# A change to a kernel

A Trainium2 kernel in raw Bass. Each change is traced through the code before it is run; then its result is given, and at the end why.

## The inputs

From the reference program:

~~~python
D_MODEL = 1024
BATCH = 1
SEQ = 256
DEPTH = 2
MEM_LEN = 256
N_EVEN = (DEPTH + 1) // 2
N_ODD = DEPTH // 2
D_FF = 2816
NORM_EPS = 1e-6
ATTN_BLOCK = 128
RET_HEADS = 4
RET_DK = 128
RET_DV = 128
RET_CHUNK = 128
RET_ROPE_BASE = 10000.0
SSM_HEADS = 8
SSM_HEAD_DIM = 64
SSM_D_INNER = SSM_HEADS * SSM_HEAD_DIM
SSM_D_STATE = 64
SSM_GROUPS = 2
SSM_CONV = 4
SSM_CHUNK = 128
SSM_CONV_DIM = SSM_D_INNER + 2 * SSM_GROUPS * SSM_D_STATE
EVEN_SPLITS = (RET_HEADS * RET_DK, RET_HEADS * RET_DK, RET_HEADS * RET_DV, RET_HEADS * RET_DV, SSM_D_INNER, SSM_CONV_DIM, SSM_HEADS)
EVEN_IN = sum(EVEN_SPLITS)
EVEN_MIX = RET_HEADS * RET_DV + SSM_D_INNER
NSA_HEADS = 8
NSA_KV_HEADS = 2
NSA_HEAD_DIM = 64
NSA_CMP_BLOCK = 32
NSA_CMP_STRIDE = 16
NSA_CMP_HIDDEN = 256
NSA_SEL_BLOCK = 64
NSA_TOPN = 16
NSA_WINDOW = 512
NSA_SEL_QBLOCK = 64
NSA_FORCE_SCORE = 1e6
SWA_HEADS = 8
SWA_KV_HEADS = 2
SWA_HEAD_DIM = 64
SWA_WINDOW = 128
ODD_IN = sum(ODD_SPLITS)
XATTN_HEADS = 4
~~~

The reference program's inputs, by name, type and shape:

~~~text
x: float32 [1, 256, 1024]
mem: float32 [1, 256, 1024]
norm_w: float32 [2, 4, 1024]
final_norm_w: float32 [1024]
mem_norm_w: float32 [1024]
ffn_w_gate: float32 [2, 2, 1024, 2816]
ffn_w_up: float32 [2, 2, 1024, 2816]
ffn_w_down: float32 [2, 2, 2816, 1024]
xattn_wq: float32 [2, 1024, 1024]
xattn_wkv: float32 [2, 1024, 2048]
xattn_wo: float32 [2, 1024, 1024]
even_w_in: float32 [1, 1024, 3336]
even_w_out: float32 [1, 1024, 1024]
ssm_conv_w: float32 [1, 4, 768]
ssm_conv_b: float32 [1, 768]
ssm_dt_bias: float32 [1, 8]
ssm_a_log: float32 [1, 8]
ssm_d: float32 [1, 8]
ssm_norm_w: float32 [1, 512]
odd_w_in: float32 [1, 1024, 2072]
odd_w_out: float32 [1, 1024, 1024]
nsa_cmp_pe: float32 [1, 2, 32, 64]
nsa_cmp_w1: float32 [1, 2, 2048, 256]
nsa_cmp_w2: float32 [1, 2, 256, 64]
swa_sinks: float32 [1, 8]
~~~

## The kernel

This version passes the check below. Parts that the changes do not touch are left out, as marked.

~~~python
from contextlib import ExitStack
import numpy as np
import concourse.bass as bass
from concourse import mybir
F32 = mybir.dt.float32
F32R = mybir.dt.float32r
BF16 = mybir.dt.bfloat16
ALU = mybir.AluOpType
ACT = mybir.ActivationFunctionType
AX = mybir.AxisListType
P = 128
SEQ, MEM, D = 256, 256, 1024
# ... lines 13 to 15 left out
CW = 256
FJ = DFF // CW
CHUNK = KT * CW
EPS = 1e-6
RING = 3
WARM = 13
BIG = 1e30
RET_H, DK = 4, 128
# ... lines 24 to 27 left out
HD, NH = 64, 8
N_CMP, CMP_STRIDE, CMP_BLK = 15, 16, 32
CMP_PAIRS = CMP_BLK // 2
# ... lines 31 to 41 left out
def shape_constants():
# ... lines 43 to 45 left out
        at, w = CONSTS[name]
# ... lines 47 to 64 left out
    for par in range(2):
        pick[2 * np.arange(P // 2) + par, par, np.arange(P // 2)] = 1
    put("pick", pick)
    pair = np.zeros((P, 32))
# ... lines 69 to 87 left out
    at, n = {}, 0
# ... lines 89 to 118 left out
def build(nc, d, out):
    at, n_chunks = chunk_plan()
    ctx = ExitStack()
    with ctx:
# ... lines 123 to 128 left out
        ps = ctx.enter_context(nc.psum_tensor("ps", [P, 8, 512], F32))
# ... lines 130 to 137 left out
        raw = sb("raw", [P, RING, CHUNK])
        w_hi = sb("w_hi", [P, RING, CHUNK], F32R)
        w_lo = sb("w_lo", [P, RING, CHUNK], F32R)
# ... lines 141 to 163 left out
        w2 = sb("w2", [P, 2, 2, HD])
        pe_pairs = sb("pe_pairs", [P, 2, CMP_PAIRS])
        ssm_nw = sb("ssm_nw", [P, SSM_IN])
        def part(at_, shape):
            size = int(np.prod(shape))
            assert at_ + size <= ARENA, (at_, shape)
            v = arena[:, at_:at_ + size]
            if len(shape) == 1:
                return v
            names = "abcde"[:len(shape)]
            sizes = {k: s for k, s in zip(names[1:], shape[1:])}
            return v.rearrange(f"p ({' '.join(names)}) -> p {' '.join(names)}", **sizes)
# ... lines 176 to 183 left out
        def mask(name):
            a, w = MASKS[name]
            return masks[:, a:a + w]
# ... lines 187 to 190 left out
        raw_in = [sem(f"raw_in{i}") for i in range(RING)]
# ... lines 192 to 247 left out
        def w_view(ap):
            return ap.rearrange("(k p) c -> p k c", p=P)
        def pieces_of(name):
            kind = name[0]
            if kind == "even":
                s = name[1]
                col = {"q": 0, "k": 512, "v": 1024, "g": 1536, "z": 2048, "x": 2560}[s[0]] + CW * int(s[1])
                return [(("k", CW), w_view(d["even_w_in"][0][:, col:col + CW]))]
# ... lines 256 to 264 stand in the diff
                kv, half = name[1] // 2, name[1] % 2
                return [(("k", CW), d["nsa_cmp_w1"][0, kv].rearrange("(k p) c -> p k c", p=P)
                         [:, 8 * half:8 * half + 8, :])]
            layer, i = name[1], name[2]
            if kind == "kv":
                return [(("k", CW), w_view(d["xattn_wkv"][layer][:, i * CW:(i + 1) * CW]))]
            if kind == "wq":
                return [(("k", CW), w_view(d["xattn_wq"][layer][:, i * CW:(i + 1) * CW]))]
            src = d["xattn_wo"][layer] if kind == "wo" else d["even_w_out" if layer == 0 else "odd_w_out"][0]
            return [(("k", D), src[2 * P * i:2 * P * (i + 1), :].rearrange("(k p) c -> p k c", p=P))]
        order = sorted((v, k) for k, v in at.items() if k[0] != "ffn")
        named = {v: k for v, k in order}
        pieces = [len(pieces_of(named[n])) if n in named else 1 for n in range(n_chunks)]
        def landed(n):
# ... lines 279 to 288 stand in the diff
        g_act = part(0, [512])
        gu = part(512, [512])
        gate_lo, gate, up_lo, up = (part(1024 + 512 * i, [2, SEQ]) for i in range(4))
        squares_out = part(3072, [TT, 2, 512])
        rstd_row = part(6144, [SEQ])
        gu_hi, gu_lo, gu_hi_last, gu_lo_last = (
            arena_r[:, i * 512:(i + 1) * 512].rearrange("p (k c) -> p k c", k=2) for i in range(4))
        class Even:
# ... lines 297 to 307 left out
            kT = part(7552, [TT, RET_H, P])
# ... lines 309 to 337 left out
                     "seg_mm", "seg_exp", "mt_done", "xdt_done", "xdtd_done", "qk_T", "qkT_done",
                     "kz_done", "ret_s_mm", "s_done", "st_mm", "st_done", "ret_kv_mm", "kvs_done",
                     "y_mm", "yoff_mm", "y_read", "o_mm", "o_read", "dx_done", "y_sq", "o_sq", "o_ssq",
                     "y_rstd", "o_rstd", "mix_done", "y_ready"):
            even_sems[name] = sem("e_" + name)
        es = even_sems
# ... lines 344 to 361 stand in the diff
            gT = part(9216, [SEQ])
            pT = [part(9728, [3, 4, P]), part(4096, [3, 4, P])]
            small = part(11264, [120])
            gates = small[:, 0:48]
            nmax, rs, fac, es = ([part(11384 + 16 * j, [8]), part(11392 + 16 * j, [8])] for j in range(4))
            cmax = small[:, 80:96]
            csum = small[:, 96:112]
            nmax2 = small[:, 112:120]
        od = Odd
        os_ = {name: sem("o_" + name) for name in (
            "read", "gate_mm", "gT_done", "gate_T", "gates_done", "zeros_set", "hr_done", "hid_T",
            "pick_mm", "xc_done", "xc_hi_done", "xc_lo_done",
            "hid_done", "c2_mm", "c2_read", "cs_mm", "cs_in", "cs_exp", "pc_done", "pc_T", "pcT_done",
            "s_mm", "nmax_done", "p_exp", "p_done", "p_T", "pT_act", "pT_dve", "pv_mm")}
        class Cross:
            q = part(0, [KT, SEQ])
            p = part(2048, [XH, TT, MEM])
            pT = part(4096, [XH, 2, SEQ])
            small = part(6400, [32])
            nmax = small[:, 0:8]
            rs = small[:, 8:16]
            fac = small[:, 16:24]
        cr = Cross
        xs_ = {name: sem("x_" + name) for name in (
            "q_read", "s_mm", "nmax", "p_exp", "p_done", "p_T", "pT_done", "pv_mm")}
        KV_BANK = [(4, 3, 3, 5, 6, 5, 7, 4), (4, 4, 4, 3, 3, 3, 3, 4)]
# ... lines 388 to 390 left out
        OT_BASE = {"cross0": 0, "odd": 4, "cross1": 8}
        UNITS = [(0, 0), (1, 0), (0, 1), (1, 1), (2, 0), (2, 1)]
        PV_AFTER = [1, 3, 4, 5]
        PV_BANK = [7, 7, 7, 0]
# ... lines 395 to 397 left out
        def small_loads():
            rows = [d["ssm_dt_bias"][0], d["ssm_a_log"][0], d["ssm_d"][0], d["swa_sinks"][0]]
            w_in = {"dt": d["even_w_in"][0][:, EVEN_IN - SSM_H:EVEN_IN], "gate": d["odd_w_in"][0][:, 1280:1304]}
            loads = [(consts[:, P:CONST_W], d["consts"][:, P:]), (masks_f, d["masks"]),
                     (small_w[:, DT_AT:GATE_AT].rearrange("p (k c) -> p k c", k=KT), w_view(w_in["dt"])),
                     (small_w[:, GATE_AT:GATE_AT + KT * 3 * NH].rearrange("p (k c) -> p k c", k=KT),
                      w_view(w_in["gate"])),
                     (w2[:, 0, :, :], d["nsa_cmp_w2"][0, 0].rearrange("(t p) c -> p t c", p=P)),
                     (w2[:, 1, :, :], d["nsa_cmp_w2"][0, 1].rearrange("(t p) c -> p t c", p=P)),
                     (ssm_nw[:, :], d["ssm_norm_w"][0].partition_broadcast(P))]
            loads += [(head_rows[:, i, :], r.partition_broadcast(P)) for i, r in enumerate(rows)]
# ... lines 409 to 418 left out
        def _(sp):
            def load(n, dst_view, src):
                if n >= RING:
                    sp.wait_ge(lo_done, n - RING + 1)
                sp.dma_start(dst_view, src).then_inc(raw_in[n % RING], 16)
            def named_chunks(first, last):
                for n in range(first, last):
# ... lines 426 to 433 stand in the diff
                            for w in ("ffn_w_gate", "ffn_w_up"))
                down = d["ffn_w_down"][layer, which].rearrange("(j k p) c -> j p k c", k=2, p=P)
                if first:
                    for kh in range(2):
                        ks = slice(4 * kh, 4 * kh + 4)
                        sp.dma_start(turned_raw[:, ks, :], d["xT"][:, ks, :]).then_inc(xT_in[kh], 16)
                        sp.dma_start(slot_k(base, CW)[:, ks, :], gate[0][:, ks, :])\
                          .then_inc(raw_in[0] if kh else first_in, 16)
                else:
                    load(base, slot_k(base, CW), gate[0])
                load(base + 1, slot_k(base + 1, CW), up[0])
                def turn(j):
                    for c, (w, width, row) in enumerate(((gate, CW, j + 1), (up, CW, j + 1), (down, D, j))):
                        n = base + 2 + c
                        if not (first and isinstance(j, int) and j == 0 and c == 0):
                            sp.wait_ge(lo_done, j * 3 + (n - RING + 1))
                        sp.dma_start(slot_k(n, width),
                                     w[bass.ds(row, 1)].rearrange("a p k c -> (a p) k c"))\
                          .then_inc(raw_in[n % RING], 16)
                        if first and isinstance(j, int) and j + c == 0:
                            for t in range(TT):
                                sp.dma_start(x[:, t, :], d["x"][0, t * P:(t + 1) * P, :]).then_inc(x_in[t], 16)
                if first:
                    turn(0)
                    turn(1)
                    sp.dma_start(mem_rows, d["mem"][0].rearrange("(t p) c -> p t c", p=P)).then_inc(mem_in, 16)
                    sp.wait_ge(start_done, KT)
                    sp.dma_start(turned_raw, d["memT"][:, :, :]).then_inc(memT_in, 16)
                    tables = small_loads()
                    for j in range(2, 6):
                        turn(j)
                        for dst, src in tables[3 * (j - 2):3 * (j - 1)]:
                            sp.dma_start(dst, src).then_inc(small_in, 16)
                    for j, (a, b) in ((6, (0, 4)), (7, (4, 7))):
                        turn(j)
                        with nc.allow_non_contiguous_dma(reason="a few KB of per-channel columns"):
                            for dst, src in strided_loads()[a:b]:
                                sp.dma_start(dst, src).then_inc(small_in, 16)
                with sp.Fori(8 if first else 0, FJ - 1) as j:
                    turn(j)
                n = base + FFN_CHUNKS - 1
                load(n, slot_k(n, D), down[FJ - 1])
# ... lines 476 to 482 left out
            for t, h in BLOCKS[:3]:
                sp.wait_ge(xn_done, 2 * t + h + 1)
                hs = slice(h * 512, (h + 1) * 512)
                sp.dma_start(out[0, t * P:(t + 1) * P, hs], xn[:, t, hs]).then_inc(out_sent, 16)
            sp.wait_ge(out_sent, 2 * 16 * TT)
        @block.scalar
        def _(act):
# ... lines 490 to 494 left out
            def hi_upto(limit):
                for n in range(made[0], min(limit, n_chunks)):
                    act.wait_ge(raw_in[n % RING], landed(n))
                    if n >= RING:
                        act.wait_ge(chunks_used, n - RING + 1)
# ... lines 500 to 511 left out
            def evac_hi(w, dst, tiles=(0, 1)):
                for t in tiles:
                    for kh in range(2):
                        act.wait_ge(transposed, 4 * w + 2 * t + kh + 1)
                        nc.scalar.activation(dst[:, 4 * kh:4 * kh + 4, t * P:(t + 1) * P],
                                             ps[:, 2 * t + kh, :].rearrange("p (k c) -> p k c", c=P),
                                             ACT.Copy).then_inc(hT_hi_done, 1)
# ... lines 519 to 529 left out
            def start():
# ... lines 531 to 535 left out
                act.wait_ge(raw_in[0], landed(0))
                nc.scalar.activation(w_hi[:, 0, CHUNK // 2:], raw[:, 0, CHUNK // 2:], ACT.Copy).then_inc(hi_done, 1)
                made[0] = 1
            def row_copy(v, bank):
                act.wait_ge(row_mm, nth(v) + 1)
                nc.scalar.activation(rstd_row, ps[:, bank, 0:SEQ], ACT.Copy).then_inc(row_read, 1)
            def norm(layer, i):
# ... lines 543 to 548 left out
                if v == 2:
                    act.wait_ge(mem_row_mm, 1)
                    nc.scalar.activation(mem_row[:, :], ps[:, 5, 0:MEM], ACT.Copy).then_inc(mem_row_done, 1)
# ... lines 552 to 563 left out
            def ffn(layer, which):
                f, base = 2 * layer + which, at["ffn", layer, which]
                def gate_out(j, used):
# ... lines 567 to 569 left out
                    nc.scalar.activation(gate_lo, ps[:, 0:2, SEQ:], ACT.Copy).then_inc(gate_copied, 1)
# ... lines 571 to 575 left out
                def up_out(j, used):
# ... lines 577 to 579 left out
                    nc.scalar.activation(up_lo, ps[:, 2:4, SEQ:], ACT.Copy).then_inc(up_copied, 1)
                def hidden(count, dst):
                    act.wait_ge(mult_done, count)
                    nc.scalar.activation(dst, gu.rearrange("p (k c) -> p k c", k=2),
                                         ACT.Copy).then_inc(gu_hi_done, 1)
                def turn(j, between=lambda c: None):
                    def split(m):
                        act.wait_ge(raw_in[m % RING], (j - 1) * 16 + landed(m))
                        act.wait_ge(chunks_used, (j - 1) * 3 + (m - RING + 1))
                        nc.scalar.activation(w_hi[:, m % RING, :], raw[:, m % RING, :], ACT.Copy).then_inc(hi_done, 1)
# ... lines 590 to 635 left out
            def cross(layer):
                u = 4 * layer
                wq, wo = at["wq", layer, 0], at["wo", layer, 0]
                def exponentials(h):
                    act.wait_ge(xs_["nmax"], u + h + 1)
                    for t in range(TT):
                        nc.scalar.activation(cr.p[:, h, t, :], ps[:, 4 + h, t * MEM:(t + 1) * MEM],
                                             ACT.Exp, bias=cr.nmax[:, 2 * h + t:2 * h + t + 1],
                                             accum_out=cr.rs[:, 2 * h + t:2 * h + t + 1]).then_inc(xs_["p_exp"], 1)
# ... lines 645 to 656 left out
                for h in range(XH):
                    act.wait_ge(xs_["pv_mm"], u + h + 1)
                    nc.scalar.activation(hT_hi[:, 2 * h:2 * h + 2, :],
                                         ps[:, h, :].rearrange("p (a c) -> p a c", a=2),
                                         ACT.Copy).then_inc(oT_hi_done, 1)
# ... lines 662 to 664 left out
            def probs_out(u, h):
                act.wait_ge(xs_["p_T"], u + h + 1)
                nc.scalar.activation(cr.pT[:, h, :, :], ps[:, (3, 1, 2, 3)[h], :].rearrange("p (a c) -> p a c", a=2),
                                     ACT.Copy).then_inc(xs_["pT_done"], 1)
            def even():
# ... lines 670 to 690 left out
                for t in range(TT):
                    act.wait_ge(es["xs_T"], t + 1)
                    nc.scalar.activation(ev.xh[:, t, :, :], ps[:, 4 + t, :].rearrange("p (h c) -> p h c", h=SSM_H),
                                         ACT.Copy).then_inc(es["xh_done"], 1)
                act.wait_ge(es["xs_T"], 3)
                nc.scalar.activation(ev.b_tok, ps[:, 3, 0:P], ACT.Copy).then_inc(es["xh_done"], 1)
# ... lines 697 to 711 left out
                for i, dst in enumerate((ev.qT, ev.kT)):
                    for t in range(TT):
                        act.wait_ge(es["qk_T"], 2 * i + t + 1)
                        nc.scalar.activation(dst[:, t, :, :], ps[:, 4 + 2 * i + t, :].rearrange("p (a c) -> p a c", a=4),
                                             ACT.Copy).then_inc(es["qkT_done"], 1)
# ... lines 717 to 721 left out
                nc.scalar.activation(ev.sT, ps[:, 6, :], ACT.Copy).then_inc(es["st_done"], 1)
                kv_chunk(0, 1)
                act.wait_ge(es["ret_kv_mm"], 1)
                nc.scalar.activation(ev.kv, ps[:, 6, :].rearrange("p (a c) -> p a c", a=4),
                                     ACT.Copy).then_inc(es["kvs_done"], 1)
# ... lines 727 to 740 left out
            def tokens_out(dst, bank, func):
                for t in range(TT):
                    ins = nc.scalar.activation(dst[:, t, :], ps[:, bank, t * CW:(t + 1) * CW], func,
# ... lines 744 to 749 left out
            def odd():
                def weights_read(b):
                    act.wait_ge(os_["pc_T"], b + 1)
                    nc.scalar.activation(od.pcT[0:N_CMP, 2 * b:2 * b + 2, :],
                                         ps[0:N_CMP, 7, :].rearrange("p (h c) -> p h c", h=2),
                                         ACT.Copy).then_inc(os_["pcT_done"], 1)
                def hidden_turned(kv):
                    act.wait_ge(os_["hid_T"], kv + 1)
                    nc.scalar.activation(od.hid[:, kv, :, :],
                                         ps[:, 4 + kv, 0:64].rearrange("p (q c) -> p q c", q=2)[:, :, 0:2 * N_CMP],
                                         ACT.Silu).then_inc(os_["hid_done"], 1)
                act.wait_ge(os_["gate_mm"], 1)
                nc.scalar.activation(od.gT[0:3 * NH, :], ps[0:3 * NH, 3, 0:SEQ], ACT.Copy).then_inc(os_["gT_done"], 1)
                for c, name in enumerate(ODD_ORDER):
                    if c == 0:
                        act.wait_ge(chunks_used, at["odd", name] + 1)
                        row_copy(6, 6)
                    hi_upto(at["odd", name] + 4)
# ... lines 768 to 774 left out
                        ins.then_inc(os_["gates_done"], 1)
                    if c == 3:
                        act.wait_ge(os_["xc_done"], 1)
                        nc.scalar.activation(od.xc_hi, od.xc.rearrange("p k i g n -> p (k i) (g n)"), ACT.Copy)\
                          .then_inc(os_["xc_hi_done"], 1)
                for kv, name in enumerate(("qs1", "a")):
# ... lines 781 to 796 stand in the diff
                unit_exp(0, 0)
                unit_exp(0, 1)
                act.wait_ge(os_["c2_mm"], 2)
                nc.scalar.activation(od.vc[0:N_CMP, :, :], ps[0:N_CMP, 7, 64:192].rearrange("p (g c) -> p g c", g=2),
                                     ACT.Copy).then_inc(os_["c2_read"], 1)
                act.wait_ge(os_["cs_in"], 1)
                nc.scalar.activation(od.pc, od.pc, ACT.Exp).then_inc(os_["cs_exp"], 1)
                kv_chunk(1, CS_FILL)
                for u in range(6):
                    if u < 5:
                        unit_exp(u + 1, 0)
                    for b in range(2):
                        act.wait_ge(os_["p_T"], 3 * u + b + 1)
                        if b == 0 and u >= 2:
                            act.wait_ge(os_["pv_mm"], pv_before(u))
                        nc.scalar.activation(od.pT[u % 2][:, b, :, :], ps[:, 4 + b, :].rearrange("p (h c) -> p h c", h=4),
                                             ACT.Copy).then_inc(os_["pT_act"], 1)
# ... lines 814 to 821 left out
                    if u in PV_AFTER:
                        r = PV_AFTER.index(u)
                        act.wait_ge(os_["pv_mm"], r + 1)
                        nc.scalar.activation(hT_hi[:, 2 * r:2 * r + 2, :],
                                             ps[:, PV_BANK[r], :].rearrange("p (a c) -> p a c", a=2),
                                             ACT.Copy).then_inc(oT_hi_done, 1)
            def unit_exp(u, t):
                i = u % 2
                act.wait_ge(os_["nmax_done"], 2 * u + t + 1)
                if u >= 2 and t == 0:
                    act.wait_ge(os_["p_T"], 3 * (u - 1))
                for h in range(4):
# ... lines 834 to 840 stand in the diff
                if u >= 4 and t:
                    ins = nc.scalar.activation(od.es[i], od.es[i], ACT.Exp)
                ins.then_inc(os_["p_exp"], 1)
            def small_tables(c):
                if c == 0:
                    act.wait_ge(small_in, SMALL)
                    act.wait_ge(small_w_set, 1)
                    nc.scalar.activation(small_w_hi[:, 0:SMALL_W], small_w, ACT.Copy)
                elif c == 1:
                    nc.scalar.activation(masks[:, :], masks_f, ACT.Copy).then_inc(consts_made, 1)
# ... lines 851 to 866 left out
            odd()
# ... lines 868 to 875 left out
            nc.scalar.activation(xn[:, 1, 512:], xn[:, 1, 512:], ACT.Copy, scale=rstd[:, 1:2]).then_inc(last_scaled, 1)
# ... lines 877 to 879 left out
        def _(dve):
# ... lines 881 to 886 left out
            def lo_upto(limit):
                for n in range(made[0], min(limit, n_chunks)):
                    dve.wait_ge(hi_done, n + 1)
                    for hi, lo, src in parts_of(n):
                        ins = V.tensor_tensor(lo, src, hi.bitcast(F32), ALU.subtract)
                    ins.then_inc(lo_done, 1)
                    made[0] = n + 1
            def norm_rows():
                hs = slice(512, 1024)
                dve.wait_ge(norm_w_in, 16)
                dve.wait_ge(x_added, 4 * 8)
                V.tensor_tensor(xn[:, 1, hs], x[:, 1, hs], norm_w[:, hs], ALU.mult).then_inc(last_weighted, 1)
                for t, h in BLOCKS[:3]:
                    hs = slice(h * 512, (h + 1) * 512)
                    dve.wait_ge(rstd_done, 2 * 9 + t + 1)
                    dve.wait_ge(x_weighted, 2 * t + h + 1)
                    V.tensor_scalar(xn[:, t, hs], xn[:, t, hs], rstd[:, t:t + 1], None, ALU.mult).then_inc(xn_done, 1)
# ... lines 904 to 913 left out
            def turned_lo(v, hi, lo, ks, hi_sem, done):
# ... lines 915 to 918 left out
            def start():
                turned_lo(0, hT_hi, hT_lo, range(4), start_hi, start_done)
                dve.wait_ge(first_in, 16)
                V.tensor_copy(w_hi[:, 0, 0:CHUNK // 2], raw[:, 0, 0:CHUNK // 2]).then_inc(first_half_done, 1)
                turned_lo(0, hT_hi, hT_lo, range(4, KT), start_hi, start_done)
                dve.wait_ge(first_half_done, 1)
            def k_out(layer, i):
                dve.wait_ge(chunks_used, at["kv", layer, i] + 1)
                dve.wait_ge(mem_row_done, 1)
                V.tensor_tensor(keys(layer, i),
                                ps[:, KV_BANK[layer][i], :].rearrange("p (a c) -> p a c", a=2),
                                mem_row[:, :].unsqueeze(1).to_broadcast([P, 2, MEM]), ALU.mult).then_inc(k_read, 1)
            def evac_lo(w, hi, lo, tiles=(0, 1)):
                for t in tiles:
                    for kh in range(2):
                        dve.wait_ge(hT_hi_done, 2 * t + kh + 1)
                        ks, ts = slice(4 * kh, 4 * kh + 4), slice(t * P, (t + 1) * P)
                        V.tensor_tensor(lo[:, ks, ts], ps[:, 2 * t + kh, :].rearrange("p (k c) -> p k c", c=P),
                                        hi[:, ks, ts].bitcast(F32), ALU.subtract).then_inc(hT_done, 1)
# ... lines 938 to 957 left out
            def ffn(layer, which):
# ... lines 959 to 979 left out
                def turn(j, between=lambda c: None):
                    def split(m):
                        dve.wait_ge(hi_done, (j - 1) * 3 + (m + 1))
                        V.tensor_tensor(w_lo[:, m % RING, :], raw[:, m % RING, :],
                                        w_hi[:, m % RING, :].bitcast(F32), ALU.subtract).then_inc(lo_done, 1)
# ... lines 985 to 1028 left out
            def cross(layer):
                u = 4 * layer
                wq, wo = at["wq", layer, 0], at["wo", layer, 0]
                def maxima(h):
                    dve.wait_ge(xs_["s_mm"], u + h + 1)
                    V.tensor_reduce(cr.nmax[:, 2 * h:2 * h + 2], ps[:, 4 + h, :].rearrange("p (t c) -> p t c", t=2),
                                    axis=AX.X, op=ALU.max, negate=True).then_inc(xs_["nmax"], 1)
                def probabilities(h):
                    dve.wait_ge(xs_["p_exp"], 2 * (u + h + 1))
                    step(V.reciprocal(cr.fac[:, 2 * h:2 * h + 2], cr.rs[:, 2 * h:2 * h + 2]))
                    V.tensor_tensor(cr.p[:, h, :, :], cr.p[:, h, :, :],
                                    cr.fac[:, 2 * h:2 * h + 2].unsqueeze(2).to_broadcast([P, 2, MEM]),
                                    ALU.mult).then_inc(xs_["p_done"], 1)
# ... lines 1042 to 1063 left out
            def rotate(e, i):
# ... lines 1065 to 1068 left out
                pair = ps[:, e % 3, :].rearrange("p (t h i two) -> p t h i two", t=TT, h=2, two=2)
# ... lines 1070 to 1076 left out
            def even():
# ... lines 1078 to 1176 left out
                step(V.tensor_tensor(ev.o[:, 1, :, :], ps[:, 4, :].rearrange("p (h e) -> p h e", h=RET_H),
                                     const("xi").unsqueeze(2).to_broadcast([P, RET_H, P]), ALU.mult))
# ... lines 1179 to 1183 left out
                V.tensor_reduce(ev.osq.rearrange("p (t h) -> p t h", t=TT),
                                ev.mt[:, :, 0:4, :], axis=AX.X, op=ALU.add).then_inc(es["o_ssq"], 1)
# ... lines 1186 to 1192 left out
                for t in range(TT):
                    ins = V.tensor_tensor(ev.o[:, t, :, :], ev.o[:, t, :, :],
                                          ev.ors[:, 4 * t:4 * t + 4].unsqueeze(2).to_broadcast([P, RET_H, P]), ALU.mult)
# ... lines 1196 to 1203 left out
            def odd():
                def read(name, b):
                    n = at["odd", name]
                    dve.wait_ge(chunks_used, n + 1)
                    row = rstd_row.unsqueeze(1).to_broadcast([P, 2, SEQ])
                    if name[0] == "q":
                        dst = od.qn if name[1] == "n" else od.qs
                        m = 2 * int(name[2])
                        V.scalar_tensor_tensor(dst[:, m:m + 2, :], ps[:, b, :].rearrange("p (a c) -> p a c", a=2),
                                               HD ** -0.5, row, ALU.mult, ALU.mult).then_inc(os_["read"], 1)
                    elif name == "c":
                        for t in range(TT):
                            ins = V.tensor_scalar(od.kc[:, t, :], ps[:, b, t * CW:(t + 1) * CW], rstd[:, t:t + 1],
                                                  None, ALU.mult)
# ... lines 1218 to 1224 stand in the diff
                        ins.then_inc(os_["read"], 1)
                dve.wait_ge(row_read, nth(6) + 1)
                for c, name in enumerate(ODD_ORDER):
                    read(name, c % 3)
                    lo_upto(at["odd", name] + 4)
                    if c == 2:
# ... lines 1231 to 1237 left out
                lo_upto(at["odd", "qs1"] + 4)
                lo_upto(at["cmp", 1] + 4)
                read("a", 3)
                lo_upto(at["cmp", 3] + 3)
                maxima(0)
                probabilities(0)
                lo_upto(at["cmp", 3] + 4)
# ... lines 1245 to 1253 stand in the diff
                    ins = V.tensor_tensor(od.pc[:, t, :, :], od.pc[:, t, :, :],
                                          cb[:, t, :].unsqueeze(1).to_broadcast([P, NH, N_CMP]), ALU.add)
                step(ins)
                pcf = od.pc.rearrange("p t h n -> p (t h) n")
                step(V.tensor_reduce(od.cmax, pcf, axis=AX.X, op=ALU.max, negate=True))
                V.tensor_tensor(pcf, pcf, od.cmax.unsqueeze(2).to_broadcast([P, 16, N_CMP]), ALU.add)\
                 .then_inc(os_["cs_in"], 1)
                dve.wait_ge(os_["cs_exp"], 1)
                for t in range(TT):
                    ins = V.tensor_tensor(od.pc[:, t, :, :], od.pc[:, t, :, :],
                                          cm[:, t, :].unsqueeze(1).to_broadcast([P, NH, N_CMP]), ALU.mult)
                step(ins)
                step(V.tensor_reduce(od.csum, pcf, axis=AX.X, op=ALU.add))
# ... lines 1267 to 1270 left out
                V.tensor_tensor(pcf, pcf, od.csum.unsqueeze(2).to_broadcast([P, 16, N_CMP]), ALU.mult)\
                 .then_inc(os_["pc_done"], 1)
                k_out(1, CS_FILL)
                for u in range(6):
                    if u < 5:
                        maxima(u + 1)
                    dve.wait_ge(os_["p_T"], 3 * u + 3)
                    if u >= 2:
                        dve.wait_ge(os_["pv_mm"], pv_before(u))
                    V.tensor_copy(od.pT[u % 2][:, 2, :, :], ps[:, 6, :].rearrange("p (h c) -> p h c", h=4))\
                     .then_inc(os_["pT_dve"], 1)
# ... lines 1282 to 1287 left out
                    if u in PV_AFTER:
                        r = PV_AFTER.index(u)
                        oT_lo(OT_BASE["odd"] + r + 1, 2 * r, PV_BANK[r])
                add_residual(at["mixout", 1, 3], 1.0, ("norm", 1, 2))
            def maxima(u):
                a, g = UNITS[u]
# ... lines 1294 to 1303 stand in the diff
                        step(V.scalar_tensor_tensor(nm, sink, -1.0, od.nmax2[:, rows], ALU.mult, ALU.min))
                        ins = V.tensor_tensor(od.es[u % 2][:, rows], nm, sink, ALU.add)
                    ins.then_inc(os_["nmax_done"], 1)
            def probabilities(u):
                a, g = UNITS[u]
                i = u % 2
                fac = od.fac[i]
                dve.wait_ge(os_["p_exp"], 2 * u + 2)
# ... lines 1312 to 1318 left out
                for p, f, n in ((od.p0[i], fac[:, 0:4], P), (od.p1[i], fac[:, 4:8], SEQ)):
                    V.tensor_tensor(p, p, f.unsqueeze(2).to_broadcast([P, 4, n]), ALU.mult).then_inc(os_["p_done"], 1)
            def compress_in():
                dve.wait_ge(os_["pick_mm"], 1)
                for kv in range(2):
                    pairs = ps[:, 4, kv * 256:(kv + 1) * 256].rearrange("p (g n i) -> p g n i", g=2, i=8)
                    for half in range(2):
                        for g in range(2):
                            ins = V.tensor_tensor(
                                od.xc[:, kv, 8 * half:8 * half + 8, g, :],
                                pairs[:, g, half:half + N_CMP, :].rearrange("p n i -> p i n"),
                                pe_pairs[:, kv, 8 * half:8 * half + 8].unsqueeze(2).to_broadcast([P, 8, N_CMP]),
# ... lines 1331 to 1350 left out
            lo_upto(at["odd", ODD_ORDER[0]] + 1)
            k_out(1, 2)
            lo_upto(at["odd", ODD_ORDER[0]] + 3)
# ... lines 1354 to 1359 left out
        def _(pool):
# ... lines 1361 to 1369 left out
            def norm(v):
                dst = rstd_mem if v == 1 else rstd
                for t in range(TT):
                    if v == 9:
                        for h in range(2 - t):
                            hs = slice(h * 512, (h + 1) * 512)
                            pool.wait_ge(norm_w_in, 16)
                            pool.wait_ge(x_added, 4 * 7 + 2 * t + h + 1)
                            G.tensor_tensor(xn[:, t, hs], x[:, t, hs], norm_w[:, hs], ALU.mult).then_inc(x_weighted, 1)
# ... lines 1379 to 1387 left out
            def even():
# ... lines 1389 to 1392 left out
                for i in range(4):
                    pool.wait_ge(es["rot_read"], i + 1)
                    a, b, c, e = ev.rot
                    dst = ev.q_rot if i < 2 else ev.k_rot
                    for t in range(TT):
                        hs = slice(2 * (i % 2), 2 * (i % 2) + 2)
# ... lines 1399 to 1419 left out
                    G.tensor_scalar(ev.ld[:, t, h, :], const("after"),
                                    ev.dta[:, 8 * t + h:8 * t + h + 1], None, ALU.mult).then_inc(es["ld_done"], 1)
# ... lines 1422 to 1439 left out
        def _(pe):
            mm = nc.tensor.matmul
# ... lines 1442 to 1447 left out
            def to_features(n, dst, a_hi, a_lo, tiles=(0, 1), col0=0, ks=range(KT)):
                for m in tiles:
                    lo, hi = col0 + m * P, col0 + (m + 1) * P
# ... lines 1451 to 1533 left out
            def rstd_rows(v, bank):
                pe.wait_ge(rstd_done, 2 * v + 2)
                rows_of(rstd, bank).then_inc(row_mm, 1)
            def small_features(w0, width):
                for k in range(KT):
                    c0 = w0 + k * width
# ... lines 1540 to 1542 left out
            def small_tokens(src, width):
                for t in range(TT):
                    c0 = SEQ + t * width
# ... lines 1546 to 1608 left out
            def kv_half(layer, i, half, ks=range(KT)):
                n, bank = at["kv", layer, i], ps[:, KV_BANK[layer][i], :]
# ... lines 1611 to 1627 left out
            def cross(layer):
# ... lines 1629 to 1635 left out
                def scores(h):
# ... lines 1637 to 1644 left out
                    last.then_inc(xs_["s_mm"], 1)
                def turned(h):
                    pe.wait_ge(xs_["p_done"], u + h + 1)
# ... lines 1648 to 1650 left out
                    bank = (3, 1, 2, 3)[h]
# ... lines 1652 to 1655 left out
                    last.then_inc(xs_["p_T"], 1)
                def values(h):
# ... lines 1658 to 1663 left out
                    last.then_inc(xs_["pv_mm"], 1)
# ... lines 1665 to 1682 left out
            def even():
# ... lines 1684 to 1714 left out
                for c in range(TT):
                    cs = slice(c * P, (c + 1) * P)
                    for g in range(2):
                        gs = slice(64 * g, 64 * g + 64)
# ... lines 1719 to 1770 left out
                for g, bank in enumerate((0, 2)):
                    gs = slice(64 * g, 64 * g + 64)
# ... lines 1773 to 1804 left out
            def odd():
# ... lines 1806 to 1824 left out
                for c, name in enumerate(ODD_ORDER):
# ... lines 1826 to 1833 left out
                    if c == 3:
                        pe.wait_ge(os_["read"], 3)
                        pe.wait_ge(*kv_out(1, 2))
                        for kv in range(2):
                            for g in range(2):
                                for t in range(TT):
                                    for par in range(2):
                                        c0 = (2 * kv + g) * P + t * 64
                                        f0 = kv * P + g * HD
                                        last = mm(ps[64 * par:64 * par + 64, 4, c0:c0 + 64],
                                                  od.kc[:, t, f0:f0 + HD],
                                                  const("pick", 2, 64)[:, par, :], start=True, stop=True)
# ... lines 1846 to 1848 left out
                def compress(i):
# ... lines 1850 to 1852 left out
                    for k in range(8):
                        pair = 8 * half + k
                        c0 = (kv * CMP_PAIRS + pair) * 64
                        for w in (w_hi, w_lo):
                            last = mm(ps[:, 5 + kv, 0:2 * P], arena_r[:, c0:c0 + P], cols(w, n, k, CW, 0, CW),
                                      start=pair == 0 and w is w_hi, stop=pair == 15 and w is w_lo)
# ... lines 1859 to 1865 left out
                def hidden_turned(kv):
                    pe.wait_ge(os_["hr_done"], kv + 1)
                    for ht in range(2):
                        last = mm(ps[:, 4 + kv, 32 * ht:32 * ht + 2 * N_CMP],
                                  od.hid_rows[0:32 + 2 * N_CMP, kv, ht * P:(ht + 1) * P],
                                  const("pair")[0:32 + 2 * N_CMP, 0:2 * N_CMP], start=True, stop=True)
                    last.then_inc(os_["hid_T"], 1)
                compress(2)
                hidden_turned(0)
                compress(3)
# ... lines 1876 to 1884 stand in the diff
                pe.wait_ge(os_["read"], 8)
                pe.wait_ge(os_["c2_read"], 1)
                for t in range(TT):
# ... lines 1888 to 1894 stand in the diff
                for g in range(2):
                    for ht in range(2):
                        last = mm(ps[0:N_CMP, 7, 64 + 64 * g:128 + 64 * g],
                                  od.hid[:, 1, ht, g * N_CMP:(g + 1) * N_CMP], w2[:, 1, ht, :],
                                  start=ht == 0, stop=ht == 1)
                last.then_inc(os_["c2_mm"], 1)
                used(kv_half(1, CS_FILL, 1))
                for u in range(6):
# ... lines 1903 to 1909 left out
                    elif u == 2:
                        pe.wait_ge(oT_done, OT_BASE["odd"] + 1)
# ... lines 1912 to 1921 left out
                pe.wait_ge(oT_done, OT_BASE["odd"] + 3)
                out_chunks(at["mixout", 1, 0], lambda i: pe.wait_ge(oT_done, OT_BASE["odd"] + i + 1),
                           between=turn_ahead(7, ("norm", 1, 2)))
            def scores(u):
                a, g = UNITS[u]
                if u == 0:
# ... lines 1928 to 1952 stand in the diff
                else:
                    pe.wait_ge(os_["pT_act"], 2 * u)
                    pe.wait_ge(os_["pT_dve"], u)
                i = u % 2
                for b in range(3):
                    pe.wait_ge(os_["p_done"], 2 * u + min(b, 1) + 1)
                    for h in range(4):
                        src = od.p0[i][:, h, :] if b == 0 else od.p1[i][:, h, (b - 1) * P:b * P]
                        last = nc.tensor.transpose(ps[:, 4 + b, h * P:(h + 1) * P], src, ident)
                    last.then_inc(os_["p_T"], 1)
            def values(r):
                u, bank = PV_AFTER[r], PV_BANK[r]
                pe.wait_ge(os_["pT_act"], 2 * (u + 1))
                pe.wait_ge(os_["pT_dve"], u + 1)
                if r < 2:
                    pe.wait_ge(os_["pcT_done"], 2 * r + 2)
                elif r == 2:
                    pe.wait_ge(oT_done, OT_BASE["odd"] + 2)
                a, g = UNITS[u]
                units = [u - 1, u] if a == 1 else [u]
                def out_ps(h):
                    return ps[64 * (h % 2):64 * (h % 2) + 64, bank, (h // 2) * SEQ:(h // 2 + 1) * SEQ]
                for pair in ((0, 1), (2, 3)):
                    for w in units:
                        a_w = UNITS[w][0]
                        pT = od.pT[w % 2]
                        for h in pair:
                            mm(out_ps(h), od.v[:, a_w, 0, g * HD:(g + 1) * HD], pT[:, 0:2, h, :],
                               start=w == units[0], stop=False)
                        for h in pair:
                            last = mm(out_ps(h)[:, P:], od.v[:, a_w, 1, g * HD:(g + 1) * HD], pT[:, 2, h, :],
                                      start=False, stop=w == units[-1] and a == 2)
                    if a == 1:
                        for h in pair:
                            last = mm(out_ps(h), od.vc[0:N_CMP, g, :], od.pcT[0:N_CMP, 4 * g + h, :],
                                      start=False, stop=True)
                last.then_inc(os_["pv_mm"], 1)
            pe.wait_ge(neg_half_set, 1)
            for _ in range(WARM):
                mm(ps[:, 2, 0:P], neg_half[:, 0:1].to_broadcast([P, P]), neg_half[:, 0:1].to_broadcast([P, P]),
# ... lines 1993 to 2032 left out
~~~

## The check

Each version is built for the chip and then run in the instruction-level simulator with its race detector on. The run must end, and the outputs must be finite and agree with the reference within bounds. A version can fail by a data race, a semaphore race, a deadlock, NaN or inf, wrong values, a read of memory that it has not written, or a refusal by the build. The simulator fills memory that was never written with NaN and refuses most reads of bytes that still belong to an earlier tile.

## Change 1, to the kernel above

~~~diff
--- before.py
+++ after.py
@@ -256,9 +256,8 @@
             if kind == "odd":
                 s = name[1]
                 if s[0] == "q":
-                    base = {"n": 0, "s": 1304}[s[1]] + P * int(s[2])
-                    return [(("run", g * P), w_view(d["odd_w_in"][0][:, base + g * 256:base + g * 256 + P]))
-                            for g in range(2)]
+                    col = {"n": 0, "s": 1304}[s[1]] + CW * int(s[2])
+                    return [(("k", CW), w_view(d["odd_w_in"][0][:, col:col + CW]))]
                 col = {"c": 512, "s": 768, "w": 1024, "a": 1816}[s]
                 return [(("k", CW), w_view(d["odd_w_in"][0][:, col:col + CW]))]
             if kind == "cmp":
@@ -279,10 +278,6 @@
             return 16 * sum(pieces[m] for m in range(n % RING, n + 1, RING))
         def parts_of(n):
             slot = n % RING
-            if n in named and named[n][0] == "odd" and named[n][1][0] == "q":
-                src = raw[:, slot, :].rearrange("p (k g i c) -> p k g i c", g=2, i=2, c=HD)
-                hi, lo = (w[:, slot, :].rearrange("p (k i g c) -> p k i g c", g=2, i=2, c=HD) for w in (w_hi, w_lo))
-                return [(hi[:, :, i, :, :], lo[:, :, i, :, :], src[:, :, :, i, :]) for i in range(2)]
             return [(w_hi[:, slot, :], w_lo[:, slot, :], raw[:, slot, :])]
         def slot_k(n, width):
             return raw[:, n % RING, :].rearrange("p (k c) -> p k c", c=width)
@@ -344,18 +339,18 @@
         class Odd:
             qn = part(0, [4, SEQ])
             qs = part(1024, [4, SEQ])
-            kT = part(2048, [3, SEQ])
             v = part(2816, [3, TT, P])
             kc = part(3584, [TT, 2 * P])
             xc = part(4096, [2, CMP_PAIRS, 2, N_CMP])
             xc_parts = arena_r[:, 0:XC_W - 64].rearrange("p (q c) -> p q c", c=64)
             xc_hi, xc_lo = xc_parts[:, :, 0:2 * N_CMP], xc_parts[:, :, 32:32 + 2 * N_CMP]
             hid = part(5632, [2, 2, 2 * N_CMP])
-            kcT = part(11448, [2, N_CMP])
+            kcT = part(11448, [2, 2, N_CMP])
             vc = part(5776, [2, HD])
             pc = part(5904, [TT, NH, N_CMP])
             pcT = part(6144, [NH, SEQ])
             xn_flat = xn[:, :, :].rearrange("p t c -> p (t c)")
+            kT = [part(2048, [2, SEQ]), xn_flat[:, 1536:2048].rearrange("p (g c) -> p g c", g=2), part(3584, [2, SEQ])]
             p0 = [part(8192, [4, P]), xn_flat[:, 0:512].rearrange("p (h c) -> p h c", h=4)]
             p1 = [part(8704, [4, SEQ]), xn_flat[:, 512:1536].rearrange("p (h c) -> p h c", h=4)]
             hid_rows = part(8704, [2, 2 * P])
@@ -426,8 +421,7 @@
                     if n >= RING:
                         sp.wait_ge(lo_done, n - RING + 1)
                     for (kind, arg), src in pieces_of(named[n]):
-                        dst = slot_k(n, arg) if kind == "k" else slot_k(n, CW)[:, :, arg:arg + P]
-                        sp.dma_start(dst, src).then_inc(raw_in[n % RING], 16)
+                        sp.dma_start(slot_k(n, arg), src).then_inc(raw_in[n % RING], 16)
             def ffn(layer, which, first=False):
                 base = at["ffn", layer, which]
                 gate, up = (d[w][layer, which].rearrange("(k p) (j c) -> j p k c", p=P, c=CW)
@@ -781,16 +775,17 @@
                     hi_upto(at["cmp", kv] + 4)
                     hi_upto(at["odd", name] + 4)
                     if kv:
+                        hidden_turned(0)
                         hi_upto(at["cmp", 2] + 4)
-                        hidden_turned(0)
                     act.wait_ge(chunks_used, at["cmp", 2 * kv + 1] + 1)
                     nc.scalar.activation(od.hid_rows[0:32 + 2 * N_CMP, kv, :], ps[0:32 + 2 * N_CMP, 5 + kv, 0:2 * P],
                                          ACT.Copy).then_inc(os_["hr_done"], 1)
                 act.wait_ge(os_["c2_mm"], 1)
                 act.wait_ge(os_["zeros_set"], 1)
-                for g in range(2):
-                    gs = slice(64 * g, 64 * g + 64)
-                    last = nc.scalar.activation(od.kcT[gs, g, :], ps[gs, 7, 0:N_CMP], ACT.Copy)
+                for par in range(2):
+                    hs = slice(64 * par, 64 * par + 64)
+                    last = nc.scalar.activation(od.kcT[hs, :, par, :],
+                                                ps[hs, 7, 0:2 * N_CMP].rearrange("p (g n) -> p g n", g=2), ACT.Copy)
                 last.then_inc(os_["c2_read"], 1)
                 hi_upto(at["cmp", 3] + 4)
                 hidden_turned(1)
@@ -834,7 +829,7 @@
                     if t == 0:
                         dst, src = od.p0[i][:, h, :], ps[:, 0, h * P:(h + 1) * P]
                     else:
-                        dst, src = od.p1[i][:, h, :], ps[:, 1 + h // 2, (h % 2) * SEQ:(h % 2 + 1) * SEQ]
+                        dst, src = od.p1[i][:, h, :], ps[:, 1 + h % 2, (h // 2) * SEQ:(h // 2 + 1) * SEQ]
                     c = 4 * t + h
                     ins = nc.scalar.activation(dst, src, ACT.Exp, bias=od.nmax[i][:, c:c + 1],
                                                accum_out=od.rs[i][:, c:c + 1])
@@ -1218,7 +1213,10 @@
                         ins.then_inc(os_["read"], 1)
                     else:
                         j = "swa".index(name)
-                        V.tensor_tensor(od.kT[:, j, :], ps[:, b, 0:SEQ], rstd_row, ALU.mult)
+                        for g in range(2):
+                            for par in range(2):
+                                gs, at_ = slice(64 * g, 64 * g + 64), slice(64 * par, 64 * par + 64)
+                                V.tensor_tensor(od.kT[j][at_, g, :], ps[gs, b, 0:SEQ], rstd_row[gs, :], ALU.mult)
                         for t in range(TT):
                             ins = V.tensor_scalar(od.v[:, j, t, :], ps[:, b, SEQ + t * P:SEQ + (t + 1) * P],
                                                   rstd[:, t:t + 1], None, ALU.mult)
@@ -1245,9 +1243,10 @@
                 cm, cb = const("cmpmask", TT, N_CMP), const("cmpbias", TT, N_CMP)
                 dve.wait_ge(os_["cs_mm"], 1)
                 for t in range(TT):
-                    for g in range(2):
+                    for par in range(2):
                         src = ps[:, 4, t * 128:(t + 1) * 128].rearrange("p (m n) -> p m n", m=4)
-                        ins = V.tensor_tensor(od.pc[:, t, 4 * g:4 * g + 4, :], src[:, :, g * N_CMP:(g + 1) * N_CMP],
+                        ins = V.tensor_tensor(od.pc[:, t, :, :].rearrange("p (m q) n -> p m q n", q=2)[:, :, par, :],
+                                              src[:, :, par * N_CMP:(par + 1) * N_CMP],
                                               cm[:, t, :].unsqueeze(1).to_broadcast([P, 4, N_CMP]), ALU.mult)
                 step(ins)
                 for t in range(TT):
@@ -1294,10 +1293,14 @@
                 for t in range(TT):
                     dve.wait_ge(os_["s_mm"], 2 * u + t + 1)
                     rows = slice(4 * t, 4 * t + 4)
-                    src = ps[:, 0, :].rearrange("p (h c) -> p h c", h=4) if t == 0 else \
-                        ps[:, 1:3, :].rearrange("p b (h c) -> p (b h) c", h=2)
                     nm = od.nmax[u % 2][:, rows]
-                    ins = V.tensor_reduce(od.nmax2[:, rows] if a == 2 else nm, src, axis=AX.X, op=ALU.max, negate=True)
+                    to = od.nmax2[:, rows] if a == 2 else nm
+                    if t == 0:
+                        src = ps[:, 0, :].rearrange("p (h c) -> p h c", h=4)
+                    else:
+                        src = ps[:, 1:3, :].rearrange("p b (m c) -> p b m c", m=2)
+                        to = to.rearrange("p (m b) -> p b m", b=2)
+                    ins = V.tensor_reduce(to, src, axis=AX.X, op=ALU.max, negate=True)
                     if a == 2:
                         step(ins)
                         sink = head_rows[:, 3, 4 * g:4 * g + 4]
@@ -1876,9 +1879,9 @@
                 pe.wait_ge(os_["hid_done"], 1)
                 pe.wait_ge(os_["zeros_set"], 1)
                 for ht in range(2):
-                    for g in range(2):
-                        last = mm(ps[64 * g:64 * g + 64, 7, 0:N_CMP], w2[:, 0, ht, :],
-                                  od.hid[:, 0, ht, g * N_CMP:(g + 1) * N_CMP], start=ht == 0, stop=ht == 1)
+                    for par in range(2):
+                        last = mm(ps[64 * par:64 * par + 64, 7, 0:2 * N_CMP], w2[:, 0, ht, :],
+                                  od.hid[:, 0, ht, :], start=ht == 0, stop=ht == 1)
                 last.then_inc(os_["c2_mm"], 1)
                 hidden_turned(1)
                 scores(0)
@@ -1888,7 +1891,7 @@
                     for m in range(4):
                         c0 = 128 * t + 32 * m
                         last = mm(ps[:, 4, c0:c0 + 2 * N_CMP], od.qn[:, m, t * P:(t + 1) * P],
-                                  od.kcT.rearrange("p g n -> p (g n)"), start=True, stop=True)
+                                  od.kcT[:, m // 2, :, :].rearrange("p q n -> p (q n)"), start=True, stop=True)
                 last.then_inc(os_["cs_mm"], 1)
                 kv_half(1, CS_FILL, 0)
                 pe.wait_ge(os_["hid_done"], 2)
@@ -1928,25 +1931,34 @@
                     pe.wait_ge(os_["read"], 7)
                 else:
                     pe.wait_ge(os_["p_exp"], 2 * u - 1)
-                gs = slice(64 * g, 64 * g + 64)
                 q = od.qs if a == 2 else od.qn
                 eye = mask("eye")
+                def head(e, t, last=False):
+                    hs, m = slice(64 * (e % 2), 64 * (e % 2) + 64), 2 * g + e // 2
+                    if t == 0:
+                        return mm(ps[:, 0, e * P:(e + 1) * P], q[hs, m, 0:P], od.kT[a][hs, g, 0:P],
+                                  start=False, stop=last)
+                    c0 = (e // 2) * SEQ
+                    return mm(ps[:, 1 + e % 2, c0:c0 + SEQ], q[hs, m, P:2 * P], od.kT[a][hs, g, :],
+                              start=False, stop=last)
+                def later_mask(bank):
+                    pair = ps[:, bank, :].rearrange("p (h c) -> p h c", h=2)
+                    mm(pair, eye, mask("band1" if a == 2 else "causal1").unsqueeze(1).to_broadcast([P, 2, SEQ]),
+                       start=True, stop=False)
                 mm(ps[:, 0, :].rearrange("p (h c) -> p h c", h=4), eye,
                    mask("causal0").unsqueeze(1).to_broadcast([P, 4, P]), start=True, stop=False)
-                for m in range(4):
-                    last = mm(ps[:, 0, m * P:(m + 1) * P], q[gs, m, 0:P], od.kT[gs, a, 0:P],
-                              start=False, stop=m == 3)
-                last.then_inc(os_["s_mm"], 1)
                 if u:
                     pe.wait_ge(os_["p_exp"], 2 * u)
-                for b in range(2):
-                    mm(ps[:, 1 + b, :].rearrange("p (h c) -> p h c", h=2), eye,
-                       mask("band1" if a == 2 else "causal1").unsqueeze(1).to_broadcast([P, 2, SEQ]),
-                       start=True, stop=False)
-                    for i in range(2):
-                        last = mm(ps[:, 1 + b, i * SEQ:(i + 1) * SEQ], q[gs, 2 * b + i, P:2 * P], od.kT[gs, a, :],
-                                  start=False, stop=i == 1)
-                last.then_inc(os_["s_mm"], 1)
+                later_mask(2)
+                head(0, 0)
+                head(1, 1)
+                head(2, 0)
+                later_mask(1)
+                head(1, 0)
+                head(0, 1)
+                head(3, 0, True).then_inc(os_["s_mm"], 1)
+                head(3, 1, True)
+                head(2, 1, True).then_inc(os_["s_mm"], 1)
             def turned(u):
                 if u == 0:
                     pe.wait_ge(os_["cs_in"], 1)
~~~

### Trace

1. Hunks in order.
- `pieces_of`: a q chunk becomes one 256-column piece.
- `parts_of`: the q head shuffle goes.
- `Odd`: `kcT` grows to `[2, 2, N_CMP]`; `kT` becomes three `[2, SEQ]` views, at arena 2048, `xn_flat[1536:2048]` and arena 3584.
- SP: one kind of destination view.
- ACT `odd`: `hidden_turned(0)` moves up, and `kcT` is filled by parity.
- `unit_exp`: banks 1 and 2 are picked by `h % 2`.
- DVE `read`: four key copies per chunk.
- `pc`: heads come from parity. `maxima`: banks 1 and 2 go to a strided output.
- PE: the c2 and cs operands change, and `scores` gets a new order and new row halves.

2. q layout. `col = ... + CW * int(s[2])` gives columns 0..255 and 256..511. `read` puts 128-column tiles at `m = 2 * int(name[2])` and the next. Tile m therefore holds head 2m on partitions 0-63 and 2m+1 on 64-127. Head 4g+e sits at m = 2g + e//2, half e%2, which is exactly `head`'s `hs, m`. For g=1, e=3 this is m=3, upper half, head 7. Removing the shuffle matches.

3. DMA counts. `pieces` is computed from `len(pieces_of(...))`, and `landed` sums it. One piece gives one 16 increment per q chunk, so `raw_in` waits follow. All printed pieces have kind "k", so `slot_k(n, arg)` fits them.

4. Does each key half get the right data? `V.tensor_tensor(od.kT[j][at_, g, :], ps[gs, b, 0:SEQ], rstd_row[gs, :], ...)` runs g, par = (0,0), (0,1), (1,0), (1,1). Both inputs start at 64g, one in PSUM and one in SBUF. The output starts at 64*par. The Trainium skill's hang rule needs two SBUF tensor inputs in different quadrants, which is not the case here. All 128 partitions of both g slots are written before the final `ins.then_inc(os_["read"], 1)` on the same queue.

5. Does `kT[2]` at 3584..4095 overwrite live data? It equals `kc`, `[2, 256]` at 3584. The readers of `kc` are the pick matmuls at c == 3, inside the `ODD_ORDER` loop. `read("a", 3)` comes after that loop and waits `chunks_used >= at["odd","a"] + 1`, signalled by later PE work. The skill states that matmuls complete in program order, so the pick reads are done. `xc` begins at 4096 and `v` ends at 3584, so neither overlaps.

6. Does `kT[1]` meet a P tile? `p0[1]` takes xn_flat 0..511 and `p1[1]` 512..1535; `kT[1]` takes 1536..2047. The printed later writers of `xn` are the final norm, gated by `x_added` of the last residual, after the odd layer. An earlier user of `xn` in lines left out cannot be excluded, but none is printed. `kT[0]` takes 2048..2559, inside the old `kT` range.

7. `kcT` at 11448 with 60 columns ends at 11508, formerly 11478. `part` asserts against `ARENA`, whose value is left out. The memset behind `zeros_set` is also left out. ACT waits `zeros_set` before writing `kcT`, which a memset of the whole tile would need; a memset of only the unused halves would not. Neither unseen line gives a finding.

8. Does moving `hidden_turned(0)` deadlock ACT? It waits `hid_T >= 1`, which PE raises after `compress(2)` and its own `hr_done >= 1`. ACT raised that `hr_done` in the kv=0 trip. `compress(2)` needs chunk cmp2 split. The limits rise in the order cmp0, qs1, cmp1, a, cmp2. With a, cmp2 and cmp3 adjacent, `hi_upto(at["odd", "a"] + 4)` covers a+1 = cmp2 and a+2 = cmp3 beforehand. DVE's `lo_upto(at["cmp", 1] + 4)` reaches a+2. The skipped split, chunk a+4, is not needed by `compress(2)`. The chunk plan itself is left out; on the printed limits there is no cycle.

9. Compressed keys. c2 writes `[64, 30]` into each partition half of bank 7, with columns g*15+n. ht is outer and the halves are separate quadrants, so the second half's start leaves the first's bits alone. ACT moves columns (g, n) of half par to `kcT[hs, :, par, :]`, with the opposite half zero. cs multiplies full-height `qn[:, m]` by `kcT[:, m // 2]`: columns 0..14 come from head 2m and 15..29 from 2m+1. Group m//2 is right, as m=3 gives heads 6 and 7, group 1. DVE writes `(m q)` = 2m+par, so `pc` is in natural head order, as `pcT[..., 4 * g + h, :]` needs.

10. Score columns. Head e at t=1 goes to bank 1+e%2, column (e//2)*256. `unit_exp` reads 1+h%2 and (h//2)*256. `maxima` reads (b, m) and writes `"p (m b) -> p b m"`, column 2m+b. For e=2 that is bank 1, m=1, column 2. These agree, and the `nmax2` branch has the same order.

11. Could two row tiles now write one bank at once? The skill warns that different row tiles in one bank × quadrant collide. After the full-height masks in banks 0 and 2, the order is head(0,0) low/bank 0, head(1,1) high/bank 2, head(2,0) low/bank 0. Then `later_mask(1)` uses all 128 rows, which stands between the low and high users of bank 0. After it come head(1,0) high/0, head(0,1) low/1, head(3,0) high/0, head(3,1) high/2 and head(2,1) low/1. Within each stretch every bank has one row half. The next work, transposes, cs or the next unit's mask, is full height. The suspicion closes.

12. Accumulation and early readers. Each bank's mask has `start=True` over all 512 columns, and the heads then add. Last heads are (3,0) in bank 0, (3,1) in bank 2 and (2,1) in bank 1, each with stop. The first `s_mm` sits on head(3,0); after it only banks 2 and 1 are written, while DVE and ACT read bank 0 for t=0. The second sits on head(2,1), and in-order completion covers head(3,1).

13. Does the earlier wait on `p_exp >= 2*u` cycle? For u=1 it needs 2, from `unit_exp(0, 1)`, which ACT issues before its loop and before `unit_exp(1, 0)`. For u=5 it needs 10, from unit 4's t=1, which unit 5's scores do not feed. It also frees banks 1 and 2 before `later_mask`. Unit 2's first wait, 3, frees bank 0.

14. Readiness by unit: scores(0) waits `read` 7, with s and w written; `read` 8 follows before the a=2 units. `values` is unchanged and already uses `h % 2` halves.

15. Nothing printed fails. The riskiest new access is the mixed row halves in bank 0, closed by `later_mask(1)` between head(2,0) and head(1,0). Residual risk lies in the unprinted `ARENA`, the zeroing of `kcT` and other users of `xn`. The forecast is a pass.

Verdict before the run: it passes the check (chance of passing: 83 in 100).

### Result

The version failed with a data race.

~~~text
PsumBankConflict: PSUM bank conflict (core 0): PE WRITE(ps) and the earlier PE WRITE(ps) both use PSUM bank 0, partitions 0-31, and nothing orders them: the earlier instruction is PE instruction #5302 and engine PE is only synchronized with PE instructions through #5291. PSUM collision: two Tensor Engine matmuls from different row tiles (stationary operands at SBUF partitions 0 and 64, tiling mode 64x128) write the same PSUM bank quadrant (partitions 0-127 and 0-127) without ordering. The PE array runs different row tiles of one tiling mode concurrently; on trn2 this is NRT error 1004 (PSUM_COLLISION) at 4 or more fp32 columns per matmul and silently wrong sums at 1-2 columns.
Prior Instruction I-6639 :  PE Matmult out=[dt.float32@ps_set+256:[[4096, 128], [1, 128]]] in=[dt.float32@arena_set+2048:[[11776, 64], [1, 128]], dt.float32@arena_set+256:[[11776, 64], [1, 128]]] start_tensor_calc=False stop_tensor_calc=False tile_size=(64, 128) tile_position=(0, 0) 
Current Instruction I-6641 :  PE Matmult out=[dt.float32@ps_set+128:[[4096, 128], [1, 128]]] in=[dt.float32@arena_set+755712:[[11776, 64], [1, 128]], dt.float32@arena_set+753664:[[11776, 64], [1, 128]]] start_tensor_calc=False stop_tensor_calc=False tile_size=(64, 128) tile_position=(64, 0) 
~~~

## Trying a fix

The message reports two unordered 64x128 matmuls in bank 0. The prior, I-6639, has `kT` at 2048, `qn` at 256 and output column 256: `head(2, 0)` of unit 0, row tile 0. The current, I-6641, starts at 64*11776 + 2048 = 755712 and writes column 128: `head(1, 0)`, row tile 64. Only `later_mask(1)` stands between them, a matmul in bank 1 that signals nothing; step 11 wrongly took it for ordering. The change's `hs` by head parity puts both row halves into bank 0; formerly `gs` kept one half per unit. Banks 1 and 2 hold one parity each, and `p_exp` separates units. A repair can make PE wait for `head(2, 0)` to complete before `head(1, 0)`. A separate semaphore leaves the `s_mm` counts alone.

~~~diff
--- before.py
+++ after.py
@@ -368,5 +368,5 @@
             "pick_mm", "xc_done", "xc_hi_done", "xc_lo_done",
             "hid_done", "c2_mm", "c2_read", "cs_mm", "cs_in", "cs_exp", "pc_done", "pc_T", "pcT_done",
-            "s_mm", "nmax_done", "p_exp", "p_done", "p_T", "pT_act", "pT_dve", "pv_mm")}
+            "s_mm", "low_mm", "nmax_done", "p_exp", "p_done", "p_T", "pT_act", "pT_dve", "pv_mm")}
         class Cross:
             q = part(0, [KT, SEQ])
@@ -1953,6 +1953,7 @@
                 head(0, 0)
                 head(1, 1)
-                head(2, 0)
+                head(2, 0).then_inc(os_["low_mm"], 1)
                 later_mask(1)
+                pe.wait_ge(os_["low_mm"], u + 1)
                 head(1, 0)
                 head(0, 1)
~~~

The wait for `low_mm` at `u + 1` orders both low heads of bank 0 before `head(1, 0)` and `head(3, 0)`. The signalling matmul precedes the wait on the same queue, so it cannot deadlock, and each unit adds one. The cost is one semaphore; the total in use is not printed. The failure came in unit 0, so a fault in later units, such as the storage of `kT[1]`, could still be hidden. Chance of passing: 84 in 100.

The patched version passed the check.

The run confirms that the missing order in bank 0 was what failed the check, and that no later unit hid another fault that the check finds; the patched version was not run on a chip. The patch cures the fault: `low_mm` really orders the two row halves. It gives up any overlap of `head(2, 0)` with `head(1, 0)` and the matmuls queued behind it. Banks 1 and 2 need no such wait.

## Why change 1 failed

The deciding rule is in the Trainium skill's PSUM page and in the message: two row tiles may not write the same quadrant of one bank at the same time, and software has to synchronize them. The message shows that the check does not count an intervening full-height matmul as synchronization.

Before the change, one row half served a whole unit, and the `p_exp` waits stood between units.

Unsynchronized row tiles of one tiling mode in the same quadrant of one bank raise error 1004 at this width. Whether a full-height matmul already separates them on a chip is open, so harm there is unclear (not run).

The trace in hindsight. Step 11 went wrong. It found the mixed halves in bank 0 and listed the order correctly, then closed on "`later_mask(1)` uses all 128 rows, which stands between the low and high users of bank 0". That a full-height matmul acts as a barrier was assumed. The printed `scores` had no semaphore wait between `head(2, 0)` and `head(1, 0)`; the patched version adds one. In-order completion, cited in step 12, does not replace that wait: the skill reports row-tile collisions although matmuls complete in program order.

Step 15 repeated the error by naming the right access with the wrong closing line. Step 11's listing of banks and halves stands.

To carry over. When a change makes matmuls from different row tiles of one tiling mode, such as stationary operands at partitions 0 and 64, write the same quadrant of one PSUM bank, look for a wait or an explicit drain that orders the earlier one before the later one. Do not count an intervening full-height matmul as either.
